# A change to a kernel

A Trainium2 kernel in raw Bass. Each change is traced through the code before it is run; then its result is given, and at the end why.

## The inputs

From the reference program:

~~~python
D_MODEL = 1024
BATCH = 1
SEQ = 128
DEPTH = 2
DEC_BATCH = 1
DEC_SEQ = 512
PAST_LEN = 128
GRID_W = 64
Q_BLOCK = 128
ROPE_BASE = 10000.0
NORM_EPS = 1e-6
HA = 4
DA = 64
HB = 4
NOPE = 64
ROPE_B = 32
VB = 128
Q_LORA = 192
KV_LORA = 128
HC = 8
NC = 64
W_LORA = 64
A_LORA = 64
G_LORA = 128
WKV_LN_EPS = 64e-5
WKV_DECAY_SCALE = 0.606531
HD = 8
PD = 64
G_SSM = 2
NS = 64
CHUNK = 128
D_INNER = HD * PD
CONV_CH = D_INNER + 2 * G_SSM * NS
F_FF = 2816
A_COLS = 3 * HA * 2 * DA
B_COLS = Q_LORA + KV_LORA + ROPE_B
C_COLS = 3 * HC * NC + 2 * W_LORA + 2 * A_LORA + G_LORA
D_COLS = D_INNER + CONV_CH + HD
MIX_WIDTH = HA * 2 * DA + HB * VB
kernel_name = 'hybrid_diffusion_trunk_step'
~~~

The reference program's inputs, by name, type and shape:

~~~text
x_prompt: float32 [1, 128, 1024]
x_sample: float32 [1, 512, 1024]
cache_l0_k: float32 [1, 4, 128, 128]
cache_l0_v: float32 [1, 4, 128, 128]
cache_l0_ckv: float32 [1, 128, 128]
cache_l0_kpe: float32 [1, 128, 32]
state_l1_wkv_fwd: float32 [1, 8, 64, 64]
state_l1_wkv_bwd: float32 [1, 8, 64, 64]
state_l1_ssm_fwd: float32 [1, 8, 64, 64]
state_l1_ssm_bwd: float32 [1, 8, 64, 64]
c: float32 [1, 1024]
c_ctx: float32 [1024]
ada_w_0: float32 [1024, 6144]
ada_b_0: float32 [6144]
norm1_0: float32 [1024]
norm2_0: float32 [1024]
ffn_up_0: float32 [1024, 5632]
ffn_conv_w_0: float32 [3, 5632]
ffn_conv_b_0: float32 [5632]
ffn_down_0: float32 [2816, 1024]
l0_w_in: float32 [1024, 1888]
l0_lambda_q1: float32 [64]
l0_lambda_k1: float32 [64]
l0_lambda_q2: float32 [64]
l0_lambda_k2: float32 [64]
l0_subln: float32 [128]
l0_q_norm: float32 [192]
l0_w_uq: float32 [192, 384]
l0_kv_norm: float32 [128]
l0_w_ukv: float32 [128, 768]
l0_w_out: float32 [1024, 1024]
ada_w_1: float32 [1024, 6144]
ada_b_1: float32 [6144]
norm1_1: float32 [1024]
norm2_1: float32 [1024]
ffn_up_1: float32 [1024, 5632]
ffn_conv_w_1: float32 [3, 5632]
ffn_conv_b_1: float32 [5632]
ffn_down_1: float32 [2816, 1024]
l1_w_in: float32 [1024, 3208]
l1_mu: float32 [1920]
l1_w0: float32 [2, 512]
l1_w2: float32 [2, 64, 512]
l1_a0: float32 [2, 512]
l1_a2: float32 [2, 64, 512]
l1_g2: float32 [128, 512]
l1_k_k: float32 [512]
l1_k_a: float32 [512]
l1_r_k: float32 [8, 64]
l1_ln_w: float32 [512]
l1_ln_b: float32 [512]
l1_conv_w: float32 [3, 768]
l1_conv_b: float32 [768]
l1_A_log: float32 [2, 8]
l1_dt_bias: float32 [2, 8]
l1_D: float32 [2, 8]
l1_gnorm: float32 [512]
l1_w_out: float32 [1024, 1024]
norm_f: float32 [1024]
~~~

## The kernel

This version passes the check below. Parts that the changes do not touch are left out, as marked.

~~~python
import math
from contextlib import ExitStack
import numpy as np
import concourse.bass as bass
from concourse import mybir
F32 = mybir.dt.float32
F32R = mybir.dt.float32r
ALU = mybir.AluOpType
ACT = mybir.ActivationFunctionType
AXX = mybir.AxisListType.X
P = 128
D = 1024
KT = D // P
NL, NP_, NPAST = 512, 128, 128
NT = NL + NP_
# ... lines 16 to 21 left out
QK = NOPE + ROPE
# ... lines 23 to 25 left out
DEC = 0.606531
# ... lines 27 to 36 left out
    at, n = {}, 0
# ... lines 38 to 44 left out
        at[name] = n
        n += w
    return at, n
def const_columns():
    at, n = {}, 0
    for name, w in (("ident", P), ("blk", P), ("rotA", P), ("rotB", P), ("cosA", NL), ("sinA", NL),
                    ("cosB", NL), ("sinB", NL), ("gmask", 2 * P), ("wmask", 2 * P), ("wlev", 12 * 64),
                    ("id64", 64), ("reset65", 650), ("reset", NT), ("sel6", 6 * P), ("rmask", 8)):
        at[name] = (n, w)
        n += w
    return at, n
def build(nc, t_in, t_out):
    PC, NPAR = param_columns()
    CC, NCON = const_columns()
    ctx = ExitStack()
    with ctx:
        def sb(name, n, dt=F32):
            return ctx.enter_context(nc.sbuf_tensor(name, [P, n], dt))
        def sem(name):
            return ctx.enter_context(nc.semaphore(name))
        ps_all = ctx.enter_context(nc.psum_tensor("ps", [P, 8 * 512], F32))
        def bank(b, n=512, p0=0, p1=P):
            return ps_all[p0:p1, 512 * b:512 * b + n]
# ... lines 68 to 75 left out
        merged_b = placed("merged", KT * NT)
# ... lines 77 to 103 left out
        merged = lambda t, a=0, b=NT: tile(merged_b, t, a, b)
# ... lines 105 to 111 left out
        def plan():
            def ada(l, b):
                blocks.append(("ada", kblock(t_in[f"ada_w_{l}"], 512 * b, 512 * b + 512)))
            for l in range(2):
# ... lines 116 to 118 left out
                win = t_in[f"l{l}_w_in"]
# ... lines 120 to 126 left out
                for b in range(2):
                    blocks.append(("wout", kblock(t_in[f"l{l}_w_out"], 512 * b, 512 * b + 512)))
                up, down = t_in[f"ffn_up_{l}"], t_in[f"ffn_down_{l}"]
# ... lines 130 to 151 left out
        def sg(name):
            if name not in S:
                S[name] = sem(name)
            return S[name]
# ... lines 156 to 169 left out
        def mm(pe, out, lhsT, rhs, first=True, last=True):
            return pe.matmul(out, lhsT, rhs, start=first, stop=last)
        def project(pe, pair, lhs, rhs, nk, p1=P, toks=SEG, p0=0, before=None):
            for k in range(nk):
                if before is not None:
                    before(k)
                for a, b in toks:
                    ins = mm(pe, ps_all[p0:p1, 1024 * pair + a:1024 * pair + b], lhs(k), rhs(k, a, b),
                             k == 0, k == nk - 1)
            return ins
        def pair_ap(pair, a=0, b=NT, p0=0, p1=P):
            return ps_all[p0:p1, 1024 * pair + a:1024 * pair + b]
        CUT = 3 * P
        EARLY, LATE = ((0, CUT),), ((CUT, NT),)
        def spair(pair, a=0, b=NT, p0=0, p1=P, cut=NT // 2):
            o = 1024 * pair + 512 - cut
            return ps_all[p0:p1, o + a:o + b]
        def project_split(pe, pair, wh, wl, xh, xl, nk, before=None, p1=P, toks=HALF, cut=NT // 2):
# ... lines 188 to 257 left out
        def root(i, heads):
            return small[:, 110 + 10 * (i % 2):110 + 10 * (i % 2) + NCH * heads]
        def token_sums(pe, pair, squares, col, first, last):
            heads = col.shape[1]
            for c in range(NCH):
                ins = pe.matmul(ps_all[:, 1024 * pair + heads * c:1024 * pair + heads * c + heads], squares[:, P * c:P * c + P], col,
                                start=first and c == 0, stop=last, skip_group_check=True)
            return ins
        spread_rows = lambda half: stat[:, NT * half:NT * half + NT] if half < 2 else sqb[:, 0:NT]
        def spread(dve, i, half, heads):
            to = spread_rows(half).rearrange("p (c e x) -> p c e x", c=NCH, e=heads)
            r = root(i, heads).rearrange("p (c e) -> p c e", c=NCH)
            return dve.tensor_copy(to, r.unsqueeze(3).to_broadcast([P, NCH, heads, P // heads]))
        def turn_back(pe, pair, half):
            for c in range(NCH):
                ins = pe.transpose(ps_all[:, 1024 * pair + P * c:1024 * pair + P * c + P],
# ... lines 274 to 281 left out
        def norm_act(act, shift):
# ... lines 283 to 285 left out
            act.activation(root(0, 1), bank(6, NCH), ACT.Sqrt, bias=small[:, 16:17], scale=1.0 / D)\
# ... lines 287 to 345 left out
        def part_sum(pe, s, p):
            a, b = PARTS[p]
            for i, m in enumerate((6, 7)):
# ... lines 349 to 353 left out
                for c in range(a // P, b // P):
                    ins = pe.matmul(bank(6 + p)[:, c - a // P:c - a // P + 1], tile(sqb, i)[:, P * c:P * c + P], ones[:, 0:1],
                                    start=i == 0 and c == a // P, stop=i == 1, skip_group_check=True)
# ... lines 357 to 363 left out
        def part_root(act, s, p):
            a, b = PARTS[p]
            act.wait_ge(sg("norm_sum"), part_sem(s, p))
            act.activation(small[:, 110 + a // P:110 + b // P], bank(6 + p, (b - a) // P), ACT.Sqrt, bias=small[:, 16:17],
                           scale=1.0 / D).then_inc(sg("norm_root"), 1)
# ... lines 369 to 645 left out
        def ffn_act(act, l, shift):
            for m in range(FT):
                for half in range(2):
# ... lines 649 to 652 left out
                    act.activation(tile(cacc, 2 * (m % 2) + half), spair(n % 3, cut=up_cut(n)), ACT.Identity,
                                   bias=pc(f"ffn_b{l}", half * FT + m), scale=cw(l, 1, half * FT + m))\
# ... lines 655 to 858 left out
        def mix0_act(act):
# ... lines 860 to 863 left out
            for m in range(8):
                act.wait_ge(sg("m0_prod"), n + 1)
                psum = lambda a, b: pair_ap(n % 3, a, b) if m < 4 else spair(n % 3, a, b)
                if m < 4:
                    act.activation(q(m), psum(0, NT), ACT.Copy, scale=DA ** -0.5).then_inc(sg("m0_copied"), 1)
# ... lines 869 to 902 left out
            def low_root(k):
                _, mat, scale, eps, _ = low_norms[2][k]
                act.wait_ge(sg("st_sum"), 2 + k)
                act.activation(root(k, 1), bank(6, NCH), ACT.Sqrt, bias=small[:, eps:eps + 1], scale=scale).then_inc(sg("st_root"), 1)
            squares(0)
            for tt in range(5):
# ... lines 909 to 917 left out
                elif tt == 3:
                    act.wait_ge(sg("lam_sum"), 1)
                    act.activation(small[:, 28:30], bank(5, 2), ACT.Exp).then_inc(sg("lam_exp"), 1)
# ... lines 921 to 1061 left out
        def att_act(act, g):
# ... lines 1063 to 1065 left out
            def exps(u, s):
# ... lines 1067 to 1075 left out
                act.activation(pb, pair_ap(i % 2, 0, w), ACT.Exp, bias=small[:, c:c + 1],
                               accum_out=small[:, c + 4:c + 5]).then_inc(sg(x + "exp"), 1)
            def out(hd):
                act.wait_ge(sg(x + "values"), latent_at(hd))
                act.activation(merged(4 * g + hd, 0, NL), bank(6), ACT.Copy).then_inc(sg(x + "out"), 1)
# ... lines 1081 to 1098 left out
            for u in range(ROUNDS):
# ... lines 1100 to 1108 left out
                if g == 1 and u in OUT_SPLIT_AT:
                    t = OUT_SPLIT_AT.index(u)
# ... lines 1111 to 1131 left out
        def att_dve(dve, g, ch):
# ... lines 1133 to 1163 left out
            for u in range(len(units)):
# ... lines 1165 to 1169 left out
                else:
# ... lines 1171 to 1173 left out
                    if u - 1 in OUT_SPLIT_AT:
                        split_rest(OUT_SPLIT_AT.index(u - 1))
# ... lines 1176 to 1200 left out
        def sub_scale_dve(dve, i):
# ... lines 1202 to 1204 left out
            else:
                part = merged_b[:, 0:4 * NT].rearrange("p (t n) -> p t n", n=NT)[:, :, NL:NT]
# ... lines 1207 to 1219 left out
        def up0_query_act(act, hd):
            act.wait_ge(sg("u0_prod"), hd + 1)
            act.activation(q_b[0:QK, NT * hd:NT * hd + NT], pair_ap(hd % 2, 0, NT, 0, QK), ACT.Copy,
                           scale=QK ** -0.5).then_inc(sg("u0_copied"), 1)
# ... lines 1224 to 1263 left out
        def up0_act(act):
# ... lines 1265 to 1269 left out
            act.activation(sub_rows, pair_ap(3), ACT.Sqrt, bias=small[:, 16:17], scale=1.0 / P).then_inc(sg("head_root"), 1)
# ... lines 1271 to 1303 left out
        zg_b, xs_b, bc_b, dq_b = tk(4 * NT), tk(4 * NT), tk(2 * NT), tk(NT)
# ... lines 1305 to 1334 left out
        def mix1_pe(pe):
            n = 0
            for q, cols in enumerate(IN_COLS):
# ... lines 1338 to 1356 left out
                for m in range(cols):
# ... lines 1358 to 1371 left out
                    for j in KK_AT.get(n - 2, ()):
                        pe.wait_ge(sg("head_sq"), 4 + j + 1)
                        for k in range(NCH):
                            ins = pe.matmul(bank(6)[:, 10 * j + 2 * k:10 * j + 2 * k + 2], tile(sqb, j % 2)[:, P * k:P * k + P], blk2,
                                            start=j == 0 and k == 0, stop=True, skip_group_check=True)
# ... lines 1377 to 1389 left out
        def first_bend(act, i):
            act.wait_ge(sg("wkv_lora"), i + 1)
            half = lambda b: bank(b, 320).rearrange("p (c t) -> p c t", c=5)
            act.activation(sw65[:, 5 * i:5 * i + 5, 1:65], half(6), ACT.Tanh, bias=hb_b[:, 0:1], scale=0.5)\
                .then_inc(sg("low_ready"), 1)
            act.activation(c10(agx_b)[:, 5 * i:5 * i + 5, :], half(7), ACT.Tanh, bias=hb_b[:, 8:9], scale=0.5)\
# ... lines 1396 to 1405 left out
        def p1_dst(n):
            if n < 4:
                return zg_b, n, None
# ... lines 1409 to 1421 left out
        def softplus_act(act):
            act.wait_ge(sg("sp_abs"), 1)
            act.activation(spa[0:104, :], spa[0:104, :], ACT.Exp, scale=-1.0).then_inc(sg("dt_steps"), 1)
# ... lines 1425 to 1427 left out
        def mix1_act(act):
            act.activation(small[0:56, EXPA:EXPA + 1], pc("A_log", 0, 1, 0, 56), ACT.Exp).then_inc(sg("dt_steps"), 1)
            act.wait_ge(sg("mu_ready"), 1)
            for n in range(26):
# ... lines 1432 to 1440 left out
                act.activation(tile(buf, t), spair(n % 3), ACT.Identity, bias=b, scale=w1).then_inc(sg("p1_centre"), 1)
# ... lines 1442 to 1450 left out
                for j in KK_AT.get(n, ()):
# ... lines 1452 to 1455 left out
                    act.activation(tile(sqb, j % 2), k_(j), ACT.Square, scale=pc("k_k", j)).then_inc(sg("head_sq"), 1)
# ... lines 1457 to 1492 left out
        def mix1_dve(dve, ch):
# ... lines 1494 to 1505 left out
            for n in range(26):
                if n in in_start and in_start[n] + 1 < len(IN_COLS):
                    in_lo(dve, in_start[n] + 1)
                if n < 4:
                    dve.wait_ge(sg("p1_prod"), n + 1)
                    dve.tensor_copy(tile(zg_b, n), spair(n % 3, cut=in_cut(n))).then_inc(sg("p1_done"), 1)
# ... lines 1512 to 1544 left out
        sst = tk(2 * 256)
# ... lines 1546 to 1548 left out
        M_b, _, er_b, ct_b = tk(2 * 1024), tk(2 * 512), tk(2 * 512), tk(2 * 512)
# ... lines 1550 to 1553 left out
        er = lambda u: er_b[:, 512 * (u % 3):512 * (u % 3) + 512] if u % 3 < 2 else work[:, 2048:2560]
        xde_b = work[:, SSD0:SSD0 + 2 * 512]
        xtok = merged_b[:, 0:5 * 512]
        UNITS = [(d, c) for s in range(4) for d, c in ((0, s), (1, 3 - s))] + [(0, 4), (1, 4)]
# ... lines 1558 to 1565 left out
                                 c_gm[:, :].rearrange("p (d t) -> p d t", d=2).unsqueeze(2).to_broadcast([P, 2, 4, P]),
                                 1e30, -1e30, ALU.mult, ALU.add))
            ch(dve.tensor_copy(sel_r[:, :], c_sel))
            dve.tensor_copy(ident_r[:, :], ident[:, :]).then_inc(sg("ssd_never"), 1)
        PREP_BANKS = ((0, 1, 4), (6, 7, 5), (2, 3, 4), (0, 1, 5), (6, 7, 4))
        PREP_SKIP = ((), (0, 1), (2,), (3,), ())
        def ssd_prep_dve(dve, ch):
            for c, (_, mixed, second) in enumerate(PREP_BANKS):
                dve.wait_ge(sg("ssd_tok"), c + 1)
                dve.tensor_copy(gram_b[:, c, 0, :], bank(mixed)[:, 256:384])
                dve.tensor_copy(gram_b[:, c, 1, :], bank(second, P)).then_inc(sg("ssd_grcp"), 1)
                for t in PREP_SKIP[c]:
                    dve.tensor_scalar(merged(4 + t), tile(xs_b, t), small[:, DSUM + t:DSUM + t + 1], None, ALU.mult)\
                        .then_inc(sg("ssd_skip"), 1)
            dve.wait_ge(sg("ssd_grcp"), 5)
            dve.wait_ge(sg("p1_silu"), 10)
        def ssd_prep_act(act):
            for c, (tokens, mixed, _) in enumerate(PREP_BANKS):
                act.wait_ge(sg("ssd_tok"), c + 1)
                act.activation(xtok[:, 512 * c:512 * c + 512], bank(tokens), ACT.Copy)
                act.wait_ge(sg("ssd_grcp"), c + 1)
                act.activation(btok[:, P * c:P * c + P], bank(mixed)[:, 0:P], ACT.Copy)
                act.activation(tokD[:, 40 * c:40 * c + 40], bank(mixed)[:, P:P + 40], ACT.Copy).then_inc(sg("ssd_tokcp"), 1)
                if c == 0:
                    act.activation(de_b[:, 0:1], ones[:, 0:1], ACT.Exp)
        def ssd_prep_pe(pe):
            pe.wait_ge(sg("dq_ready"), 1)
            pe.wait_ge(sg("dt_steps"), 4)
            pe.wait_ge(sg("p1_silu"), 10)
            first_lora(pe, 1)
            for c, (tokens, mixed, second) in enumerate(PREP_BANKS):
                if c == 0:
                    pe.wait_ge(sg("p1_done"), 25)
                elif c == 1:
                    pe.wait_ge(sg("low_ready"), 5)
                else:
                    pe.wait_ge(sg("ssd_tokcp"), c - 1)
                    if c == 2:
                        pe.wait_ge(sg("p1_done"), 26)
                for t in range(4):
                    pe.transpose(bank(tokens)[:, P * t:P * t + P], tile(xs_b, t, P * c, P * c + P), ident[:, :])
                pe.transpose(bank(mixed)[:, 0:P], bc_b[:, P * c:P * c + P], ident[:, :])
                mm(pe, bank(mixed)[:, P:P + 40], dq_b[0:104, P * c:P * c + P], dt_turn)
                for g in range(2):
                    p0 = 64 * g
                    ins = mm(pe, bank(mixed)[:, 256:384] if g == 0 else bank(second, P),
                             bc_b[p0:p0 + 64, P * c:P * c + P], bc_b[p0:p0 + 64, NT + P * c:NT + P * c + P])
                ins.then_inc(sg("ssd_tok"), 1)
            pe.wait_ge(sg("ssd_never"), 1)
        def ssd_pe(pe):
            def decays(u):
                d, c = UNITS[u]
                pe.wait_ge(sg("ssd_rows"), EXP_ORDER.index(c) + 1)
                if u >= 2:
                    pe.wait_ge(sg("ssd_exp"), u - 1)
                else:
                    pe.wait_ge(sg("ssd_tokcp"), 4)
                for half in range(2):
                    to = bank(2 * (u % 2) + half)
                    pe.matmul(to, ident_r[:, :], never_r[:, 512 * d:512 * d + 512], start=True, stop=False, skip_group_check=True)
                    ins = pe.matmul(to, sel_r[:, P * (3 * d + half):P * (3 * d + half) + P], exp_r[c][:, :],
                                    start=False, stop=True, skip_group_check=True)
                ins.then_inc(sg("ssd_seg"), 1)
            def rows(u):
                d, c = UNITS[u]
                if u == 0:
                    pe.wait_ge(sg("ssd_tokcp"), 5)
                else:
                    pe.wait_ge(sg("ssd_er"), u)
                mm(pe, bank(4), sel_r[:, P * (3 * d + 2):P * (3 * d + 3)], exp_r[c][:, :]).then_inc(sg("ssd_acum"), 1)
            def back(u):
                d, c = UNITS[u]
# ... lines 1638 to 1656 stand in the diff
                    pe.wait_ge(sg("ssd_state"), u)
                for g in range(2):
                    ins = mm(pe, bank(7)[64 * g:64 * g + 64, 0:256], btok[:, P * c + 64 * g:P * c + 64 * g + 64],
                             xde_b[:, 512 * x + 256 * g:512 * x + 256 * g + 256])
                ins.then_inc(sg("ssd_s"), 1)
            decays(0)
            rows(0)
            decays(1)
            for u in range(10):
                if u + 1 < 10:
                    rows(u + 1)
                if u + 2 < 10:
                    decays(u + 2)
                back(u)
        def ssd_act(act):
            for u in range(10):
                d, c = UNITS[u]
                x = u % 2
                end = P - 1 if d == 0 else 0
                M3 = M_b[:, 1024 * x:1024 * x + 1024].rearrange("p (h t) -> p h t", t=P)
                act.wait_ge(sg("ssd_acum"), u + 1)
                if u >= 3:
                    act.wait_ge(sg("ssd_state"), u - 2)
                    act.wait_ge(sg("ssd_ct"), u - 2)
                act.activation(er(u), bank(4), ACT.Exp).then_inc(sg("ssd_er"), 1)
                act.wait_ge(sg("ssd_seg"), u + 1)
                if u >= 2:
                    act.wait_ge(sg("ssd_y"), u - 1)
                    act.wait_ge(sg("ssd_xde"), u - 1)
                for hd in range(8):
                    ins = act.activation(M3[:, hd, :], ps_all[:, 1024 * x + P * hd:1024 * x + P * hd + P], ACT.Exp,
                                         bias=tokD[:, 40 * c + 32 * d + hd:40 * c + 32 * d + hd + 1])
# ... lines 1689 to 1701 stand in the diff
                d, c = UNITS[u]
                x = u % 2
                pool.wait_ge(sg("ssd_er"), u + 1)
                by_r = lambda b: b.rearrange("p (r t) -> p r t", t=P)
                pool.tensor_tensor(by_r(ct_b[:, 512 * x:512 * x + 512]), by_r(er(u)), bc_b[:, NT + P * c:NT + P * c + P].unsqueeze(1).to_broadcast([P, 4, P]),
                                   ALU.mult).then_inc(sg("ssd_ct"), 1)
                pool.wait_ge(sg("ssd_ct"), u + 1)
                pool.wait_ge(sg("ssd_de"), u + 1)
                if u >= 2:
                    pool.wait_ge(sg("ssd_s"), u - 1)
# ... lines 1712 to 1721 stand in the diff
                dve.wait_ge(sg("ssd_de"), u + 1)
                M = M_b[:, 1024 * (u % 2):1024 * (u % 2) + 1024].rearrange("p (g r t) -> p g r t", g=2, r=4)
                dve.tensor_tensor(M, M, gram_b[:, c, :, :].unsqueeze(2).to_broadcast([P, 2, 4, P]), ALU.mult).then_inc(sg("ssd_m"), 1)
            def back(u):
                d, c = UNITS[u]
                x = u % 2
# ... lines 1728 to 1757 stand in the diff
                        .then_inc(sg("wkv_scan"), 1)
                if u == 7:
                    dve.wait_ge(sg("wkv_scan"), 1)
                    r = small[:, KK_ROOT:KK_ROOT + 10].rearrange("p (c e) -> p c e", c=NCH)
                    dve.tensor_copy(spread_of(0).rearrange("p (c e x) -> p c e x", c=NCH, e=2),
                                    r.unsqueeze(3).to_broadcast([P, NCH, 2, 64])).then_inc(sg("wkv_spread"), 1)
            dve.wait_ge(sg("ssd_state"), 10)
        NC, CL, JOBS = NT // 64, 64, 8
        GSZ = NC * 2 * 192
        tk = area(0)
        AR_b, BK_b = tk(2 * (64 + 2 * NT)), tk(3 * NT)
        UV_b, sf_b = tk(4 * NT), tk(512)
        assert 2688 + 3 * NT + 4 * NT + 512 >= W0 + 4 * NT
        c_reset2, c_wmask, c_wlev, c_id64 = tk(650), tk(2 * P), tk(12 * 64), tk(64)
        assert 2688 + 3 * NT + 4 * NT + 512 + 650 + 2 * P + 13 * 64 <= W0 + 8 * NT
        pv_b, _ = tk(36), tk(24)
        RH_b, X_b, XT_b = tk(4 * NT), tk(2 * NT), tk(2 * NT)
        cum_b, swx_b = tk(650), tk(650)
        V_b, W_b, RP_b, PH_b, ZP_b = tk(NT), tk(NT), tk(NT), tk(NT), tk(NT)
        assert 2688 + 3 * NT + 8 * NT + 9 * NT + 3 * 650 + 572 + 2 * P + 13 * 64 <= CB
        assert 2688 + 3 * NT + 8 * NT + 8 * NT + 3 * 650 + 572 + 2 * P + 13 * 64 <= SSD_C + NT + 6 * P + 8 + 512 + 2 * P
        SCAN_STORED = 16 * 5
        s0_b = ring[:, 2 * GSZ:2 * GSZ + 512]
        assert 2 * GSZ + 512 <= RING * SLOT
        en_b, agx_b, km_b = stat[:, 0:650], sqb[:, 0:NT], sqb[:, NT:2 * NT]
        c10 = lambda ap: ap.rearrange("p (c t) -> p c t", c=NC)
        AR = lambda n: AR_b[:, 1344 * (n % 2) + 64:1344 * (n % 2) + 1344].rearrange("p (c x t) -> p c x t", c=NC, x=2)
        BK = BK_b[:, :].rearrange("p (c x t) -> p c x t", c=NC, x=3)
        G_ = lambda n: ring[:, GSZ * (n % 2):GSZ * (n % 2) + GSZ].rearrange("p (c e x) -> p c e x", c=NC, e=2)
        two = lambda buf, n: buf[:, 2 * NT * (n % 2):2 * NT * (n % 2) + 2 * NT].rearrange("p (c e x) -> p c e x", c=NC, e=2)
        UV, RH = lambda n: two(UV_b, n), lambda n: two(RH_b, n)
        one = lambda buf, n: c10(buf[:, NT * (n % 2):NT * (n % 2) + NT])
        X_, XT_ = lambda n: one(X_b, n), lambda n: one(XT_b, n)
        V_, W_, RP_, PH_, ZP_ = c10(V_b), c10(W_b), c10(RP_b), c10(PH_b), c10(ZP_b)
        en65, ep65, sw65 = c10(en_b), c10(cum_b), c10(swx_b)
        wlev = lambda d, lev: c_wlev[:, 384 * d + 64 * lev:384 * d + 64 * lev + 64]
        HALF5, THIRD = ((0, 5), (5, 10)), ((0, 4), (4, 8), (8, 10))
        ROWS = ((0, 64), (64, P))
        pv = lambda n, c, w=1: pv_b[:, 12 * (n % 3) + c:12 * (n % 3) + c + w]
        def chain_steps(d):
            lat, ctx = (list(range(8)), [8, 9]) if d == 0 else (list(range(7, -1, -1)), [9, 8])
            moves = [(a, b) for a, b in zip(lat, lat[1:])]
            return [moves[0], (ctx[0], ctx[1]), moves[1], (ctx[1], None)] + moves[2:], lat[0], ctx[0]
        BESIDE = (
            (("lora", 1, 0), ("uw", -1, 0), ("uw", -1, 1)), (("lora", 1, 1),), (), (("uw", -1, 2), ("scan", 1, 0)),
            (("phi", -1, 0), ("phi", -1, 1), ("z", -1, 0)), (("phi", -1, 2), ("start", -1, 0), ("z", -1, 1)),
            (("chain", -1, 0), ("prod", 1, 0), ("yi", -1, 0), ("prod", 1, 1), ("yi", -1, 1), ("chain", -1, 1)),
            (("prod", 1, 2), ("vt", 1, 0)),
            (("prod", 1, 3), ("prod", 1, 4)), (("chain", -1, 2), ("vt", 1, 1)), (("atok", 1, 0),),
            (("vt", 1, 2), ("gram", 1, 0), ("chain", -1, 3)), (("gram", 1, 1),), (("chain", -1, 4),),
            (("gram", 1, 2), ("chain", -1, 5)), (("atok", 1, 1), ("lkv", 1, 0), ("chain", -1, 6)),
            (("bktok", 1, 0), ("lkv", 1, 1)), (("chain", -1, 7), ("bktok", 1, 1)), (("x0", 1, 0), ("chain", -1, 8)),
            (("x0", 1, 1), ("ye", -1, 0), ("ye", -1, 1)))
        TURNED = (0, "scan", 1, 2, 3)
        ONCE = {1: (("sums", 0, 0),), 4: (("spread", 1, 0),), 6: (("turn", 1, 0),), 7: (("turn", 1, 1), ("spread", 2, 0)),
                9: (("turn", 2, 0), ("turn", 2, 1), ("spread", 3, 0)), 11: (("turn", 3, 0), ("turn", 3, 1), ("spread", 4, 0)),
                13: (("turn", 4, 0), ("turn", 4, 1))}
        def wkv_first():
            return [("turn", 0, 0), ("turn", 0, 1)] + [("vt", 0, i) for i in range(3)] + [("squares", 0, 0)] + \
                [("prod", 0, i) for i in range(5)] + \
                [("gram", 0, i) for i in range(3)] + [("bktok", 0, 0), ("bktok", 0, 1)] + \
                [("atok", 0, 0), ("atok", 0, 1), ("lkv", 0, 0), ("lkv", 0, 1), ("x0", 0, 0), ("x0", 0, 1)]
        def wkv_last(n):
            return [("uw", n, q) for q in range(3)] + [("phi", n, q) for q in range(3)] + \
                [("start", n, 0), ("z", n, 0), ("z", n, 1)] + \
                [("yi", n, 0), ("yi", n, 1)] + [("chain", n, i) for i in range(9)] + [("ye", n, 0), ("ye", n, 1)]
        def wkv_order():
            yield from wkv_first()
            for n in range(JOBS):
                for slot, beside in enumerate(BESIDE):
                    lev, what = 1 + slot // 4, slot % 4
                    yield ("v", "v", "xt", "xt")[what], n, (lev, what % 2)
                    if n == 0:
                        yield from ONCE.get(slot, ())
                    for kind, to, i in beside:
# ... lines 1833 to 1859 left out
        def wkv_pe(pe):
            for kind, n, i in wkv_order():
                j, d = n // 2, n % 2
                if kind == "sums":
                    to = claim(pe, kind, n, i)
                    pe.wait_ge(sg("head_sq"), 4 + 4 + 1)
                    for t in range(4):
                        for c in range(NCH):
                            ins = pe.matmul(bank(to)[:, c:c + 1], square_of(t)[:, P * c:P * c + P], ones[:, 0:1],
                                            start=t == 0 and c == 0, stop=t == 3, skip_group_check=True)
# ... lines 1870 to 2033 left out
        def wkv_act(act):
            act.wait_ge(sg("wkv_half"), 1)
            for kind, n, i in wkv_order():
# ... lines 2037 to 2043 left out
                elif kind == "sums":
                    act.wait_ge(sg("head_sum"), 1 + 4 + 1)
                    done(act.activation(root(0, 1), bank(bank_of(kind, n, i), NCH), ACT.Sqrt, bias=small[:, 16:17], scale=1.0 / 512))
                elif kind == "lora":
                    act.wait_ge(sg("wkv_lora"), 2 * n + i + 1)
                    done(act.activation(sw65[:, 5 * i:5 * i + 5, 1:65], half(), ACT.Tanh,
                                        bias=hb_b[:, 4 * d + j:4 * d + j + 1], scale=0.5))
                    done(act.activation(c10(agx_b)[:, 5 * i:5 * i + 5, :], half(1), ACT.Tanh,
                                        bias=hb_b[:, 8 + 4 * d + j:9 + 4 * d + j], scale=0.5), 1)
                elif kind == "scan":
                    act.wait_ge(sg("wkv_scan"), n + 1)
                    act.activation(en_b[:, :], cum_b[:, :], ACT.Exp, scale=-0.5 * DEC)
                    act.activation(cum_b[:, :], cum_b[:, :], ACT.Exp, scale=0.5 * DEC).then_inc(sg("wkv_exp"), 1)
# ... lines 2057 to 2094 left out
        def wkv_dve(dve, ch):
# ... lines 2096 to 2100 left out
            dve.wait_ge(sg("wkv_loaded"), 16 * 4)
            many = lambda ap, k: ap.unsqueeze(1).to_broadcast([P, k, ap.shape[1]])
            links = 0
            for kind, n, i in wkv_order():
# ... lines 2105 to 2132 left out
                elif kind == "scan":
                    dve.wait_ge(sg("wkv_sw"), 2 * n + 2)
                    dve.tensor_tensor_scan(cum_b[:, :], c_reset2[:, :], swx_b[:, :], 0.0, ALU.mult, ALU.add)\
                        .then_inc(sg("wkv_scan"), 1)
                elif kind == "prod":
# ... lines 2138 to 2140 left out
                    if i == 0:
                        if d == 0:
                            dve.wait_ge(*evacuated("turn", TURNED.index(j), 1))
# ... lines 2144 to 2147 left out
                    elif i == 1:
                        dve.wait_ge(sg("wkv_ag"), n + 1)
                        dve.wait_ge(sg("wkv_exp"), n + 1)
# ... lines 2151 to 2163 left out
                elif kind == "gram":
                    dve.wait_ge(sg("wkv_gram"), 3 * n + i + 1)
                    c0, c1 = THIRD[i]
                    for e in range(2):
                        done(dve.tensor_tensor(G_(n)[:, c0:c1, e, 0:128], psum(128, c1 - c0, e),
                                               many(c_wmask[:, P * d:P * d + P], c1 - c0), ALU.mult), e)
                elif kind == "v":
                    lev, g = i
                    dve.wait_ge(sg("wkv_v"), 10 * n + 2 * (lev - 1) + g + 1)
                    dve.tensor_tensor(V_[:, 5 * g:5 * g + 5, :], VX(g), many(wlev(d, lev), 5), ALU.mult).then_inc(sg("wkv_vm"), 1)
# ... lines 2174 to 2182 left out
                elif kind == "phi":
# ... lines 2184 to 2187 left out
                    done(dve.tensor_tensor(PH_[:, c0:c1, :], p[:, :, 64:128], many(c_id64[:, :], c1 - c0), ALU.add))
# ... lines 2189 to 2196 left out
                elif kind == "start":
                    dve.wait_ge(sg("wkv_phi"), 3 * n + 3)
                    dve.tensor_scalar(W_[:, chain_steps(d)[1], :], s0_b[:, P * j + 64 * d:P * j + 64 * d + 64],
# ... lines 2200 to 2229 left out
        def wkv_pool(pool):
            pl = Chain(pool, "pool_chain")
            pl.n = 1
            pool.wait_ge(sg("wkv_loaded"), 16 * 4)
            for kind, n, i in wkv_order():
# ... lines 2235 to 2247 left out
                elif kind == "gram" and i == 2:
                    pool.wait_ge(*evacuated("gram", n, 2, 1))
                    for e in range(2):
                        p0, p1 = ROWS[e]
                        pl(pool.tensor_tensor(XT_(n)[p0:p1], G_(n)[p0:p1, :, e, 0:64],
                                              wlev(d, 0)[p0:p1].unsqueeze(1).to_broadcast([64, NC, 64]), ALU.mult))
                    pool.tensor_tensor(XT_(n), XT_(n), c_id64[:, :].unsqueeze(1).to_broadcast([P, NC, 64]), ALU.add)\
# ... lines 2255 to 2325 left out
        def post_act(act):
# ... lines 2327 to 2331 left out
            for j in range(4):
# ... lines 2333 to 2338 left out
                act.activation(root(st0[j], 2), bank(6, NCH * 2), ACT.Sqrt, bias=small[:, 18:19], scale=1.0 / 64)\
# ... lines 2340 to 2438 left out
            for t in range(1, 7):
                norm_add(dve, t)
            def other_rows():
                for n in range(1, ADA_FIRST):
                    ada_take_rows(dve, n)
                    ada_take_cols(dve, n - 1)
                ada_take_cols(dve, ADA_FIRST - 1)
                dve.wait_ge(sg("ada_taken"), ADA_FIRST)
                ada_gain(dve, 0, 0, ch)
            norm_dve(dve, g_eff(0), ch, other_rows)
            mix0_dve(dve, ch)
            leave_phase(dve, DVE_)
            att_dve(dve, 0, ch)
            up0_dve(dve, ch)
            att_dve(dve, 1, ch)
            dve.wait_ge(sg("ada_taken"), ADA_FIRST + 2)
            for l, i in ((0, 1), (1, 0), (1, 1)):
                ada_gain(dve, l, i, ch)
            wout_dve(dve, 0, lambda t, c: mod(0, 2, t, c), g_eff(1), lambda t, c: mod(0, 3, t, c), ch)
            ffn_dve(dve, 0, g_eff(2), lambda t, c: mod(1, 0, t, c), ch)
            leave_phase(dve, DVE_)
            part_spread(dve, 1, 1, ch)
            part_tiles(dve, 1, 1, g_eff(2), lambda t, c: mod(1, 0, t, c))
            mix1_dve(dve, ch)
            ssd_prep_dve(dve, ch)
            ssd_dve(dve, ch)
            leave_phase(dve, DVE_)
            wkv_dve(dve, ch)
            leave_phase(dve, DVE_)
            post_dve(dve, ch)
            dve.wait_ge(sg("stored"), SCAN_STORED + 16)
            wout_dve(dve, 2, lambda t, c: mod(1, 2, t, c), g_eff(3), lambda t, c: mod(1, 3, t, c), ch)
            ffn_dve(dve, 1, lambda t, c: pc("norm_f", t), None, ch)
            part_spread(dve, 3, 1, ch)
            part_tiles(dve, 3, 1, lambda t, c: pc("norm_f", t), None)
        outs = [0]
        @block.gpsimd
        def _(pool):
            con = t_in["const"]
            cs = lambda name, p0=0, p1=P: con[p0:p1, CC[name][0]:CC[name][0] + CC[name][1]]
            def store(dst, src):
                pool.dma_start(dst, src).then_inc(sg("stored"), 16)
                outs[0] += 1
            pool.dma_start(par[:, :], t_in["params"]).then_inc(sg("par_loaded"), 16)
            pool.dma_start(ident[:, :], cs("ident")).then_inc(sg("x_loaded"), 16)
            pool.dma_start(h_b[:, :].rearrange("p (t n) -> p t n", n=NT), t_in["xT"].rearrange("(t p) n -> p t n", p=P))\
                .then_inc(sg("x_loaded"), 16)
            pool.wait_ge(sg("ada_rows"), ADA_FIRST)
            for dst, src in ((blk[:, :], cs("blk")), (cosA, cs("cosA")), (sinA, cs("sinA")), (cosB, cs("cosB")), (sinB, cs("sinB")), (rotA, cs("rotA")), (rotB, cs("rotB")),
                             (wuq[:, 0:384], t_in["l0_w_uq"][0:P, :]), (wuq[0:64, 384:768], t_in["l0_w_uq"][P:QL, :]),
                             (wukv, t_in["l0_w_ukv"]),
                             (v_b[:, 2048:2560].rearrange("p (h d) -> p h d", h=4), t_in["cv"].rearrange("h t d -> t h d")),
                             (ckv_b[:, NL:NT], t_in["cckvT"]), (kpe_b[64:QK, NL:NT], t_in["ckpeT"])):
                pool.dma_start(dst, src).then_inc(sg("m0_loaded"), 16)
            pool.dma_start(k_b[:, :].rearrange("p (h n) -> p h n", h=4)[:, :, NL:NT], t_in["ckT"].rearrange("h d t -> d h t"))\
                .then_inc(sg("m0_loaded"), 16)
            pool.dma_start(rt_b[:, 0:P], cs("ident")).then_inc(sg("m0_loaded"), 16)
            pool.dma_start(rt_b[:, P:2 * P], cs("ident")).then_inc(sg("m0_loaded"), 16)
            leave_phase(pool, POOL_)
            store(t_out["k"].rearrange("h d t -> d h t"), k_b[:, :].rearrange("p (h n) -> p h n", h=4)[:, :, KP0:NK])
            store(t_out["v"], v_b[:, 2560:3072])
            store(t_out["ckv"], ckv_b[:, KP0:NK])
            store(t_out["kpe"], kpe_b[64:QK, KP0:NK])
            pool.wait_ge(sg("stored"), 16 * outs[0])
            up0_pool(pool)
            leave_phase(pool, POOL_)
            for dst, src in ((c_reset, cs("reset")), (c_sel, cs("sel6")), (c_rmask, cs("rmask")), (c_gm, cs("gmask")),
                             (sst, t_in["ssm0"])):
                pool.dma_start(dst, src).then_inc(sg("ssd_loaded"), 16)
            for dst, src in ((w2s, t_in["l1_w2"].rearrange("i r n -> (i r) n")), (a2s, t_in["l1_a2"].rearrange("i r n -> (i r) n")),
                             (g2s, t_in["l1_g2"])):
# ... lines 2510 to 2517 stand in the diff
            wkv_pool(pool)
            leave_phase(pool, POOL_)
            store(t_out["wkv"], sf_b)
            pool.wait_ge(sg("stored"), 16 * outs[0])
            for p, (a, b) in enumerate(PARTS):
                for t in range(0, KT, 4):
                    pool.wait_ge(sg("norm_scaled"), part_count(3, p, t + 3))
                    store(t_out["yT"][P * t:P * t + 4 * P, a:b].rearrange("(t p) n -> p t n", p=P),
                          hn_b[:, NT * t:NT * t + 4 * NT].rearrange("p (t n) -> p t n", n=NT)[:, :, a:b])
# ... lines 2527 to 2536 stand in the diff
                for src, kt, c0, width, row in parts:
                    dst = ring[:, (n % RING) * SLOT:(n % RING) * SLOT + kt * row].rearrange("p (k c) -> p k c", k=kt)
                    sp.dma_start(dst[:, :, c0:c0 + width], src).then_inc(full[n % RING], 16)
def pack_columns(v):
    return np.ascontiguousarray(np.asarray(v).reshape(-1, P).T)
def shape_constants():
    at, n = const_columns()
    out = np.zeros((P, n), np.float32)
    def put(name, a):
        c, w = at[name]
        a = np.asarray(a, np.float32)
        out[:a.shape[0], c:c + w] = a.reshape(a.shape[0], w)
    i = np.arange(P)
    put("ident", np.eye(P))
    put("blk", (i[:, None] // 64 == i[None, :] // 64))
    pos = np.arange(NL)
    row, col = (pos // 64).astype(np.float32), (pos % 64).astype(np.float32)
    def tables(dim, reps, offset):
        quarter = dim // 4
        inv = (np.float32(10000.0) ** (-np.arange(quarter, dtype=np.float32) / np.float32(quarter))).astype(np.float32)
        cos, sin = np.zeros((P, NL), np.float32), np.zeros((P, NL), np.float32)
        rot = np.zeros((P, P), np.float32)
        for r in range(reps):
            for part, ps in enumerate((row, col)):
                for m in range(quarter):
                    ang = (ps * inv[m]).astype(np.float32)
                    a = offset + r * dim + part * 2 * quarter + m
                    b = a + quarter
                    cos[a] = cos[b] = np.cos(ang)
                    sin[a], sin[b] = -np.sin(ang), np.sin(ang)
                    rot[b, a] = rot[a, b] = 1.0
        return cos, sin, rot
    for x, args in (("A", (DA, 2, 0)), ("B", (ROPE, 1, NOPE))):
        cos, sin, rot = tables(*args)
        put("cos" + x, cos), put("sin" + x, sin), put("rot" + x, rot)
    s, t = i[:, None], i[None, :]
    put("gmask", np.stack([t >= s, t <= s], 1))
    s, t = i[:, None] % 64, np.arange(64)[None, :]
    put("wmask", np.concatenate([t > s, t >= s, t < s, t <= s], 1))
    lev = []
    for d in range(2):
        for b in range(6):
            w = 1 << b
            same = (s // (2 * w)) == (t // (2 * w))
            lower = same & (s % (2 * w) >= w) & (t % (2 * w) < w)
            upper = same & (s % (2 * w) < w) & (t % (2 * w) >= w)
            lev.append(lower if (d == 0) != (b == 0) else upper)
    put("wlev", np.concatenate(lev, 1))
    put("id64", s == t)
    put("reset65", np.tile((np.arange(650) % 65 != 0)[None], (P, 1)))
    put("reset", np.tile((np.arange(NT) % P != 0)[None], (P, 1)))
    sel6, rmask = np.zeros((P, 6, P)), np.zeros((P, 8))
    for d, base in enumerate((0, 32)):
        for part in range(3):
            for hd in range(8):
                row = base + 8 * part + hd
                sel6[row, 3 * d + hd // 4] = 1
                sel6[row, 3 * d + 2, 64 * (hd // 4):64 * (hd // 4) + 64] = 1
                rmask[row, hd % 4] = 1
                rmask[row, 4], rmask[row, 5] = -(part >= 1), -(part >= 2)
    put("sel6", sel6), put("rmask", rmask)
    return out
A_ROWS = (3 * 512 + 128, 3 * 512 + 256)
def lay_out(inp):
    f = {k: np.asarray(v) for k, v in inp.items()}
    at, n = param_columns()
    par = np.zeros((P, n), np.float32)
    def put(name, cols):
        par[:, at[name]:at[name] + cols.shape[1]] = cols
    put("cond", np.stack([pack_columns(f["c"][0]), pack_columns(f["c_ctx"])], 2).reshape(P, 16))
# ... lines 2607 to 2636 left out
    arrays = {
        "params": par, "const": shape_constants(),
# ... lines 2639 to 2641 left out
        "ssm0": ssm, "wkv0": wkv,
# ... lines 2643 to 2652 left out
def kernel(**inputs):
# ... lines 2654 to 2657 left out
    t_in = {k: nc.dram_tensor("in_" + k, v.shape, mybir.dt.from_np(v.dtype), kind="ExternalInput").ap()
            for k, v in arrays.items()}
    t_out = {k: nc.dram_tensor("out_" + k, s, F32, kind="ExternalOutput").ap() for k, s in OUTS.items()}
    build(nc, t_in, t_out)
# ... lines 2662 to 2670 left out
~~~

## The check

Each version is built for the chip and then run in the instruction-level simulator with its race detector on. The run must end, and the outputs must be finite and agree with the reference within bounds. A version can fail by a data race, a semaphore race, a deadlock, NaN or inf, wrong values, a read of memory that it has not written, or a refusal by the build. The simulator fills memory that was never written with NaN and refuses most reads of bytes that still belong to an earlier tile.

## Change 1, to the kernel above

~~~diff
--- before.py
+++ after.py
@@ -1638,19 +1638,19 @@
                 x = u % 2
                 pe.wait_ge(sg("ssd_ct"), u + 1)
                 pe.wait_ge(sg("ssd_m"), u + 1)
-                if u >= 1:
-                    pe.wait_ge(sg("ssd_yread"), u)
                 if u >= 2:
+                    pe.wait_ge(sg("ssd_yread"), u - 1)
                     pe.wait_ge(sg("ssd_state"), u - 1)
-                out = lambda hd: bank(5 + hd // 4)[64 * (hd % 2):64 * (hd % 2) + 64, P * (hd % 4 // 2):P * (hd % 4 // 2) + P]
-                for heads in ((0, 1, 4, 5), (2, 3, 6, 7)):
-                    for hd in heads:
-                        mm(pe, out(hd), xtok[:, 512 * c + 64 * hd:512 * c + 64 * hd + 64],
-                           M_b[:, 1024 * x + P * hd:1024 * x + P * hd + P], True, False)
-                    for hd in heads:
-                        g, r = hd // 4, hd % 4
-                        ins = mm(pe, out(hd), sst[64 * g:64 * g + 64, 256 * d + 64 * r:256 * d + 64 * r + 64],
-                                 ct_b[64 * g:64 * g + 64, 512 * x + P * r:512 * x + P * r + P], False, True)
+                def out(hd):
+                    return bank(5 + x)[64 * (hd % 2):64 * (hd % 2) + 64, P * (hd // 2):P * (hd // 2) + P]
+                for hd in range(8):
+                    pe.matmul(out(hd), xtok[:, 512 * c + 64 * hd:512 * c + 64 * hd + 64],
+                              M_b[:, 1024 * x + P * hd:1024 * x + P * hd + P], start=hd < 2, stop=False, skip_group_check=True)
+                for hd in range(8):
+                    g, r = hd // 4, hd % 4
+                    ins = pe.matmul(out(hd), sst[64 * g:64 * g + 64, 256 * d + 64 * r:256 * d + 64 * r + 64],
+                                    ct_b[64 * g:64 * g + 64, 512 * x + P * r:512 * x + P * r + P],
+                                    start=False, stop=True, skip_group_check=True)
                 ins.then_inc(sg("ssd_y"), 1)
                 pe.wait_ge(sg("ssd_xde"), u + 1)
                 if u >= 1:
@@ -1689,13 +1689,12 @@
                 ins.then_inc(sg("ssd_exp"), 1)
                 act.wait_ge(sg("ssd_exp"), u + 1)
                 act.activation(de_b[:, 8 * x:8 * x + 8], M3[:, :, end], ACT.Copy).then_inc(sg("ssd_de"), 1)
-                if u == 7:
-                    act.wait_ge(sg("wkv_scan"), 1)
-                    act.activation(en_b[:, :], cum_b[:, :], ACT.Exp, scale=-0.5 * DEC)
-                    act.activation(cum_b[:, :], cum_b[:, :], ACT.Exp, scale=0.5 * DEC).then_inc(sg("wkv_exp"), 1)
+            act.wait_ge(sg("wkv_scan"), 1)
+            act.activation(en_b[:, :], cum_b[:, :], ACT.Exp, scale=-0.5 * DEC)
+            act.activation(cum_b[:, :], cum_b[:, :], ACT.Exp, scale=0.5 * DEC).then_inc(sg("wkv_exp"), 1)
             act.wait_ge(sg("p1_done"), 26)
             act.activation(low(2), low(2), ACT.Tanh, scale=0.5).then_inc(sg("low_ready"), 1)
-        def ssd_pool(pool, loads):
+        def ssd_pool(pool):
             by_head = lambda b, o: b[:, o:o + 512].rearrange("p (h t) -> p h t", t=64)
             pool.wait_ge(sg("ssd_tokcp"), 5)
             for u in range(10):
@@ -1712,10 +1711,6 @@
                 pool.tensor_tensor(by_head(xde_b, 512 * x), by_head(xtok, 512 * c),
                                    de_b[:, 8 * x:8 * x + 8].unsqueeze(2).to_broadcast([P, 8, 64]), ALU.mult).then_inc(sg("ssd_xde"), 1)
                 pool.wait_ge(sg("ssd_xde"), u + 1)
-                if 1 <= u <= len(loads):
-                    pool.wait_ge(sg("ssd_tok"), 5)
-                    pool.wait_ge(sg("ssd_skip"), 4)
-                    pool.dma_start(*loads[u - 1]).then_inc(sg("reset_loaded" if u == 1 else "wkv_loaded"), 16)
         def ssd_dve(dve, ch):
             def weigh(u):
                 d, c = UNITS[u]
@@ -1728,30 +1723,27 @@
                 end = P - 1 if d == 0 else 0
                 if u == 0:
                     dve.wait_ge(sg("ssd_skip"), 4)
-                dve.wait_ge(sg("ssd_y"), u + 1)
-                y4 = merged_b[:, 4 * NT:8 * NT].rearrange("p (g t n) -> p g t n", g=2, n=NT)[:, :, :, P * c:P * c + P]
-                yp = ps_all[:, 512 * 5:512 * 7].rearrange("p (g t n) -> p g t n", g=2, n=P)[:, :, 0:2, :]
-                dve.tensor_tensor(y4, y4, yp, ALU.add).then_inc(sg("ssd_yread"), 1)
-                if UNITS.index((1 - d, c)) < u:
-                    od = merged_b[:, 4 * NT:8 * NT].rearrange("p (f n) -> p f n", n=NT)[:, :, P * c:P * c + P]
-                    dve.wait_ge(sg("ssd_yread"), u + 1)
-                    dve.tensor_tensor(od, od, zg_b[:, :].rearrange("p (f n) -> p f n", n=NT)[:, :, P * c:P * c + P], ALU.mult)
                 dve.wait_ge(sg("ssd_s"), u + 1)
                 if u in (6, 7):
                     dve.memset(sst[:, 256 * d:256 * d + 256], 0.0).then_inc(sg("ssd_state"), 1)
-                    return
-                S3 = sst[:, 256 * d:256 * d + 256].rearrange("p (r t) -> p r t", t=64)
-                er3 = er(u).rearrange("p (r t) -> p r t", t=P)
-                for r in range(4):
-                    ins = dve.scalar_tensor_tensor(S3[:, r, :], S3[:, r, :], er3[:, r, end:end + 1], bank(7, 256)[:, 64 * r:64 * r + 64],
-                                                   ALU.mult, ALU.add)
-                ins.then_inc(sg("ssd_state"), 1)
+                else:
+                    S3 = sst[:, 256 * d:256 * d + 256].rearrange("p (r t) -> p r t", t=64)
+                    er3 = er(u).rearrange("p (r t) -> p r t", t=P)
+                    for r in range(4):
+                        ins = dve.scalar_tensor_tensor(S3[:, r, :], S3[:, r, :], er3[:, r, end:end + 1],
+                                                       bank(7, 256)[:, 64 * r:64 * r + 64], ALU.mult, ALU.add)
+                    ins.then_inc(sg("ssd_state"), 1)
+                od = merged_b[:, 4 * NT:8 * NT].rearrange("p (f n) -> p f n", n=NT)[:, :, P * c:P * c + P]
+                dve.tensor_tensor(od, od, bank(5 + x).rearrange("p (f n) -> p f n", n=P), ALU.add).then_inc(sg("ssd_yread"), 1)
+                if UNITS.index((1 - d, c)) < u:
+                    dve.wait_ge(sg("ssd_yread"), u + 1)
+                    dve.tensor_tensor(od, od, zg_b[:, :].rearrange("p (f n) -> p f n", n=NT)[:, :, P * c:P * c + P], ALU.mult)
             for u in range(11):
                 if u < 10:
                     weigh(u)
                 if u >= 1:
                     back(u - 1)
-                if u == 5:
+                if u == 9:
                     dve.wait_ge(sg("reset_loaded"), 16)
                     dve.wait_ge(sg("wkv_sw"), 2)
                     dve.tensor_tensor_scan(cum_b[:, :], c_reset2[:, :], swx_b[:, :], 0.0, ALU.mult, ALU.add)\
@@ -2510,8 +2502,7 @@
                 pool.dma_start(dst, src).then_inc(sg("lora_loaded"), 16)
             pool.wait_ge(sg("lora_loaded"), 48)
             first_sum_pool(pool, Chain(pool, "pool_chain"))
-            ssd_pool(pool, ((c_reset2, cs("reset65")), (c_wmask, cs("wmask")), (c_wlev, cs("wlev")), (c_id64, cs("id64")),
-                            (s0_b, t_in["wkv0"])))
+            ssd_pool(pool)
             leave_phase(pool, POOL_)
             store(t_out["ssm"], sst)
             assert SCAN_STORED == 16 * outs[0]
@@ -2527,10 +2518,17 @@
             pool.wait_ge(sg("stored"), 16 * outs[0])
         WKV_LEFT = 4
         first_after_wkv = max(n for n, b in enumerate(blocks) if b[0] == "win") + 1
+        part_of_const = lambda name: t_in["const"][:, CC[name][0]:CC[name][0] + CC[name][1]]
         @block.sync
         def _(sp):
             for n, (_, parts) in enumerate(blocks):
                 if n == first_after_wkv:
+                    sp.wait_ge(sg("ssd_tok"), 5)
+                    sp.wait_ge(sg("ssd_skip"), 4)
+                    sp.dma_start(c_reset2, part_of_const("reset65")).then_inc(sg("reset_loaded"), 16)
+                    for name, to in (("wmask", c_wmask), ("wlev", c_wlev), ("id64", c_id64)):
+                        sp.dma_start(to, part_of_const(name)).then_inc(sg("wkv_loaded"), 16)
+                    sp.dma_start(s0_b, t_in["wkv0"]).then_inc(sg("wkv_loaded"), 16)
                     sp.wait_ge(phase, 4 * WKV_LEFT)
                 if n >= RING:
                     sp.wait_ge(*released[n - RING])
~~~

### Trace

1. The diff, in order.
 - `back` in `ssd_pe`: the `ssd_yread` wait goes from `u` (for u >= 1) to `u - 1` (for u >= 2). All eight heads go to `bank(5 + x)`, x = u % 2, instead of banks 5 and 6 together. `start` is now `hd < 2`, with `skip_group_check=True`.
 - `ssd_act`: the `wkv_scan` wait and the two Exp on `cum_b`/`en_b` move from u == 7 to after the loop.
 - `ssd_pool`: loses `loads` and the DMAs on `reset_loaded`/`wkv_loaded`.
 - `ssd_dve.back`: drops the `ssd_y` wait, does the state update first, then the `od` add from `bank(5 + x)`.
 - `ssd_dve` loop: the scan moves from `u == 5` to `u == 9`.
 - The pool call loses its argument. `block.sync` gains five DMAs at `n == first_after_wkv`, behind `ssd_tok` 5 and `ssd_skip` 4.

2. Accumulation flags. Unit 0 writes bank 5, with head hd at partitions 64*(hd%2) and columns 128*(hd//2). Heads 0 and 1 carry `start`. The Trainium skill's PSUM page says that such a matmul clears the written bits of the whole 2 KiB bank on the quadrants it writes, so head 0 clears quadrants 0-1 and head 1 clears quadrants 2-3. Heads 2 to 7 find clear bits in their own columns and overwrite. The second loop, all `start=False`, finds set bits and adds. Columns reach 3*128+128 = 512, one bank exactly. The sums are right.

3. Head placement. Head hd is feature 64*hd, so its tile is hd//2 and its half is hd%2. `bank(5 + x).rearrange("p (f n) -> p f n", n=P)` is [128, 4, 128], and `od` is four tiles of 128 tokens. Layouts agree. One PSUM input on VectorE is legal.

4. Does PE overwrite a bank still being read? Unit 2 writes bank 5 after `ssd_yread` >= 1, which back(0) raises. Unit 9 writes bank 6 after 8, which back(7) raises. For units 0 and 1, banks 5 and 6 were last used in prep (bank 5 as `second` at c = 3, bank 6 as `tokens` at c = 4). `rows(0)` waits `ssd_tokcp` 5, and ACT reaches that only after `ssd_grcp` 5. Closed.

5. The dropped `ssd_y` wait in DVE. `dve.wait_ge(sg("ssd_s"), u + 1)` waits on PE matmuls issued after the y matmuls, and matmuls complete in program order. The y data has landed by then.

6. Consecutive `od` adds on the same chunk. `UNITS` is (0,0),(1,3),(0,1),(1,2),(0,2),(1,1),(0,3),(1,0),(0,4),(1,4). Units 3 and 4 both touch chunk 2, units 8 and 9 both touch chunk 4. Formerly PE waited `ssd_yread` 4 before the y of unit 4, which ordered the read of `od` in back(4) behind the write in back(3). Now PE waits only 3. `ssd_state` 4 is raised by back(3) before its `od` add, so it does not cover that add either. In back(3) the `ssd_yread` wait is not emitted, since `UNITS.index((0, 2))` is 4, not below 3. Nothing in weigh(5), which waits `ssd_de` 6, leads back to `ssd_yread` 4.
 The two adds are on one engine with weigh(5) and four state updates between. The skill's Vector page reports stale data for consecutive operations and that one intervening operation removed it in measurement, but it also calls for a semaphore. This is a missing order that a race detector may report; the same holds at units 8 and 9.

7. The loop block, run by hand in the new version. At u = 0 to 6 DVE runs weigh(u) and back(u-1). The block now reads `if u == 9:`, so no scan is issued at u = 5. At u = 7 DVE runs weigh(7), back(6), then meets the line just after the hunk, which the diff leaves alone:
 `if u == 7:` followed by `dve.wait_ge(sg("wkv_scan"), 1)`.
 Who has raised `wkv_scan` by then? The printed increments are the scan of this loop, now at u == 9 on this same queue, and the `"scan"` branch of `wkv_dve`, which runs after `ssd_dve` on this queue.

8. Could a left-out line raise it sooner? ACT's `act.wait_ge(sg("wkv_scan"), n + 1)` in `wkv_act` and ACT's wait for 1 before job 0's Exp both count the scan of job 0 as the first increment. `BESIDE` schedules `("scan", 1, 0)`, so `wkv_dve` takes job n = 1 onward. An earlier extra increment would let ACT read `cum_b` before its scan, in the passing version too. The count is consistent with the ssd loop being the sole first source.
 DVE therefore holds at u = 7 on a value that only its own later instruction, two trips on, can raise. The wait is in-order and never satisfied.

9. What follows from the hold. weigh(8) never runs, so `ssd_m` stays at 8 and PE stops in back(8) at `ssd_m` >= 9. ACT's post-loop `act.wait_ge(sg("wkv_scan"), 1)` cannot pass either, and later phases never start. No schedule escapes, since the order is fixed by one queue.

10. The sync loads. `reset_loaded` still gets 16, and `wkv_loaded` gets 16*3 for wmask, wlev and id64 plus 16 for `s0_b`, matching `16 * 4`. `SCAN_STORED` counts stores, not loads. `ssd_tok` 5 and `ssd_skip` 4 come from PE and DVE in prep, before the ssd loop. The new waits stand ahead of the remaining weight blocks; the SSD phase consumes no printed block, so no second cycle shows. The ring state behind `s0_b` rests on left-out lines.

11. Weighing. The missing order of step 6 occurs earlier in time, at units 3 and 4, but depends on how a same-engine read after intervening operations is judged. The hold of step 7 happens on every schedule: the scan moved behind a wait for it. The forecast is a deadlock on VectorE at trip 7, with a reported race on `od` as the lesser possibility.

Verdict before the run: it deadlocks (chance of passing: 3 in 100).

### Result

The version failed with a data race.

~~~text
PsumBankConflict: PSUM bank conflict (core 0): PE WRITE(ps) and the earlier PE WRITE(ps) both use PSUM bank 5, partitions 0-31, and nothing orders them: the earlier instruction is PE instruction #6129 and engine PE is only synchronized with PE instructions through #6109. PSUM collision: two Tensor Engine matmuls from different row tiles (stationary operands at SBUF partitions 0 and 64, tiling mode 64x64) write the same PSUM bank quadrant (partitions 0-63 and 0-63) without ordering. The PE array runs different row tiles of one tiling mode concurrently; on trn2 this is NRT error 1004 (PSUM_COLLISION) at 4 or more fp32 columns per matmul and silently wrong sums at 1-2 columns.
Prior Instruction I-6752 :  PE Matmult out=[dt.float32@ps_set+2688:[[4096, 64], [1, 128]]] in=[dt.float32@work_set+4352:[[30528, 64], [1, 128]], dt.float32@work_set+18696:[[30528, 64], [1, 64]]] start_tensor_calc=False stop_tensor_calc=True tile_size=(64, 64) tile_position=(0, 0) 
Current Instruction I-6754 :  PE Matmult out=[dt.float32@ps_set+2816:[[4096, 64], [1, 128]]] in=[dt.float32@work_set+1957888:[[30528, 64], [1, 128]], dt.float32@work_set+1972360:[[30528, 64], [1, 64]]] start_tensor_calc=False stop_tensor_calc=True tile_size=(64, 64) tile_position=(64, 0) 
~~~

## Trying a fix

Both writes are PE matmuls on bank 5. Offsets 2688 and 2816 lie 128 and 256 columns into it, so they are heads 2 and 4 of unit 0 in the second loop. Their stationary `sst` rows start at 0 and 64, but `bank(5 + x)` puts both groups on partitions 0-63. Formerly `bank(5 + hd // 4)` gave each group its own bank. Queue order does not separate these row tiles, so with both groups in one bank a completion wait or an explicit drain must stand between heads 3 and 4; counting `ssd_y` twice per unit supplies the wait.

Two slips are mended too. Step 7's wait for `wkv_scan` moves behind the scan. Step 6's `od` adds get a wait on `ssd_yread`. The last gating product now follows `ssd_state` 10, so it is counted on `ssd_skip` before the phase ends.

~~~diff
--- before.py
+++ after.py
@@ -1652,4 +1652,7 @@
                                     ct_b[64 * g:64 * g + 64, 512 * x + P * r:512 * x + P * r + P],
                                     start=False, stop=True, skip_group_check=True)
+                    if hd == 3:
+                        ins.then_inc(sg("ssd_y"), 1)
+                        pe.wait_ge(sg("ssd_y"), 2 * u + 1)
                 ins.then_inc(sg("ssd_y"), 1)
                 pe.wait_ge(sg("ssd_xde"), u + 1)
@@ -1682,5 +1685,5 @@
                 act.wait_ge(sg("ssd_seg"), u + 1)
                 if u >= 2:
-                    act.wait_ge(sg("ssd_y"), u - 1)
+                    act.wait_ge(sg("ssd_y"), 2 * (u - 1))
                     act.wait_ge(sg("ssd_xde"), u - 1)
                 for hd in range(8):
@@ -1735,8 +1738,11 @@
                     ins.then_inc(sg("ssd_state"), 1)
                 od = merged_b[:, 4 * NT:8 * NT].rearrange("p (f n) -> p f n", n=NT)[:, :, P * c:P * c + P]
+                if u >= 1:
+                    dve.wait_ge(sg("ssd_yread"), u)
                 dve.tensor_tensor(od, od, bank(5 + x).rearrange("p (f n) -> p f n", n=P), ALU.add).then_inc(sg("ssd_yread"), 1)
                 if UNITS.index((1 - d, c)) < u:
                     dve.wait_ge(sg("ssd_yread"), u + 1)
-                    dve.tensor_tensor(od, od, zg_b[:, :].rearrange("p (f n) -> p f n", n=NT)[:, :, P * c:P * c + P], ALU.mult)
+                    dve.tensor_tensor(od, od, zg_b[:, :].rearrange("p (f n) -> p f n", n=NT)[:, :, P * c:P * c + P], ALU.mult)\
+                        .then_inc(sg("ssd_skip"), 1)
             for u in range(11):
                 if u < 10:
@@ -1749,5 +1755,5 @@
                     dve.tensor_tensor_scan(cum_b[:, :], c_reset2[:, :], swx_b[:, :], 0.0, ALU.mult, ALU.add)\
                         .then_inc(sg("wkv_scan"), 1)
-                if u == 7:
+                if u == 9:
                     dve.wait_ge(sg("wkv_scan"), 1)
                     r = small[:, KK_ROOT:KK_ROOT + 10].rearrange("p (c e) -> p c e", c=NCH)
@@ -1755,4 +1761,5 @@
                                     r.unsqueeze(3).to_broadcast([P, NCH, 2, 64])).then_inc(sg("wkv_spread"), 1)
             dve.wait_ge(sg("ssd_state"), 10)
+            dve.wait_ge(sg("ssd_skip"), 9)
         NC, CL, JOBS = NT // 64, 64, 8
         GSZ = NC * 2 * 192
~~~

Head 3's completion covers heads 0 to 2, so row tile 64 starts after row tile 0 has written. ACT's wait doubles with the count, and `ssd_skip` ends at 4 plus five chunks, 9, with the added increments ordered after the four counted ones. No semaphore is added. The remaining risk lies in left-out lines: the place of `spread_of(0)`, the ring behind the sync loads, or another user of these counts. A pass is likely. Chance of passing: 76 in 100.

The patched version passed the check.

The run confirms the repair under the check, not on a chip. Each group of four heads writes partitions 64-127 as well as 0-63, by `64 * (hd % 2)`; what `bank(5 + x)` made common to the groups is the bank. It cures the fault: row tile 64 starts after head 3 completes, in every unit. That gives up the overlap of the two row tiles; one bank per row tile, as before the change, would keep it. The other hunks were not tested alone. Only unit 4 needs the `ssd_yread` wait, since before unit 9 the wait for `wkv_scan` already covers unit 8's add, and whether the `ssd_skip` 9 wait is needed rests on the left-out `leave_phase`.

## Why change 1 failed

The deciding rule is in the message, and the Trainium skill's PSUM page states it too: different row tiles of one tiling mode run concurrently and may not write one bank × quadrant together. Disjoint columns do not help. Before the change, `bank(5 + hd // 4)` protected these lines.

A chip is harmed: the message gives error 1004 at 4 or more fp32 columns, and each matmul here has 128.

The trace in hindsight. Step 2 went wrong. It ended "The sums are right" after following only written bits and columns, without asking whether two matmuls on one engine can collide. `g, r = hd // 4, hd % 4` beside `bank(5 + x)` showed two row tiles in one bank. Step 5's completion in program order, though correct, does not stop overlap between row tiles. Step 11 therefore ranked only later faults, while the row tiles already share bank 5 in `back(0)`.

The hold of steps 7 and 8 stands on the printed lines: the failing version scans at `u == 9` but waits at `u == 7`. No run reached it, because the conflict stopped the check first. The patched version waits at `u == 9`, behind the scan.

Step 6's missing order, at units 3 and 4 and again at 8 and 9, was not run either. The patched version closes it: DVE waits for `ssd_yread` of `u` before its add.

To carry over. When a change packs matmul outputs into fewer PSUM banks, list each matmul's stationary start partition beside its bank and quadrant: different row tiles of one tiling mode (here those at 0 and 64) that write one bank × quadrant need an order beyond that of the queue, even at disjoint columns.
